# A change to a kernel

A Trainium2 kernel in raw Bass. Each change is traced through the code before it is run; then its result is given, and at the end why.

## The inputs

From the reference program:

~~~python
D_MODEL = 1024
BATCH = 1
SEQ = 256
DEPTH = 2
CTX_LEN = 256
GRID_W = 64
EPS = 1e-6
MLA_HEADS = 4
MLA_Q_RANK = 256
MLA_KV_RANK = 128
MLA_NOPE = 64
MLA_ROPE = 32
MLA_V = 64
ROPE_BASE = 10000.0
Q_BLOCK = 128
NA_HEADS = 4
NA_DIM = 64
NA_KR = 8
NA_KC = 16
ML_HEADS = 4
ML_QK = 64
ML_V = 128
ML_CHUNK = 128
N_EXPERTS = 16
D_EXPERT = 1024
EC_FACTOR = 2
MLA_W = MLA_HEADS * MLA_V
NA_W = NA_HEADS * NA_DIM
ML_W = ML_HEADS * ML_V
IN_SIZES = (MLA_Q_RANK, MLA_KV_RANK, MLA_ROPE,
            NA_W, NA_W, NA_W,
            ML_HEADS * ML_QK, ML_HEADS * ML_QK, ML_W, ML_W, 4 * ML_HEADS,
            3 * D_MODEL)
D_IN = sum(IN_SIZES)
kernel_name = 'hybrid_mla_natten_mlstm_ecmoe_diffusion'
_drawn_inputs = setup_inputs
def setup_inputs(seed: int = 0) -> dict:
    key = jax.random.key(seed)
    ks = iter(jax.random.split(key, 32))
    nrm = lambda shape, scale: jax.random.normal(next(ks), shape, jnp.float32) * scale
    L, D = DEPTH, D_MODEL
    f_bias = jnp.linspace(3.0, 6.0, ML_HEADS)
    gate_base = jnp.concatenate([jnp.zeros(ML_HEADS), f_bias, jnp.zeros(ML_HEADS), f_bias])
    return {
        'x': nrm((BATCH, SEQ, D), 1.0),
        'c': nrm((BATCH, D), 1.0),
        'ctx': nrm((BATCH, CTX_LEN, D), 1.0),
        'c_ctx': nrm((D,), 1.0),
        'w_mod': nrm((L, D, 6 * D), 0.5 * D ** -0.5),
        'b_mod': nrm((L, 6 * D), 0.02),
        'g_pre1': 1.0 + nrm((L, D), 0.02),
        'g_post1': 1.0 + nrm((L, D), 0.02),
        'g_pre2': 1.0 + nrm((L, D), 0.02),
        'g_post2': 1.0 + nrm((L, D), 0.02),
        'w_in': nrm((L, D, D_IN), D ** -0.5),
        'g_q': 1.0 + nrm((L, MLA_Q_RANK), 0.02),
        'g_kv': 1.0 + nrm((L, MLA_KV_RANK), 0.02),
        'w_uq': nrm((L, MLA_Q_RANK, MLA_HEADS, MLA_NOPE + MLA_ROPE), MLA_Q_RANK ** -0.5),
        'w_ukv': nrm((L, MLA_KV_RANK, MLA_HEADS, MLA_NOPE + MLA_V), MLA_KV_RANK ** -0.5),
        'rpb': nrm((L, NA_HEADS, 2 * NA_KR - 1, 2 * NA_KC - 1), 0.1),
        'b_ml_gates': gate_base + nrm((L, 4 * ML_HEADS), 0.1),
        'g_ml': 1.0 + nrm((L, ML_W), 0.02),
        'w_br_mla': nrm((L, MLA_W, D), MLA_W ** -0.5),
        'w_br_na': nrm((L, NA_W, D), NA_W ** -0.5),
        'w_br_ml': nrm((L, ML_W, D), ML_W ** -0.5),
        'w_out': nrm((L, D, D), D ** -0.5),
        'w_router': nrm((L, D, N_EXPERTS), D ** -0.5),
        'w_e1': nrm((L, N_EXPERTS, D, D_EXPERT), D ** -0.5),
        'w_e3': nrm((L, N_EXPERTS, D, D_EXPERT), D ** -0.5),
        'w_e2': nrm((L, N_EXPERTS, D_EXPERT, D), D_EXPERT ** -0.5),
    }
def setup_inputs(seed=0):
    import zlib
    import numpy as np
    out = dict(_drawn_inputs(seed))
    spreads = {}
    factors = {'g_post2': 3.091, 'g_q': 7.716, 'g_kv': 2.715, 'rpb': 5.281}
    for name, (base, spread) in spreads.items():
        noise = np.random.default_rng([zlib.crc32(name.encode()), seed]).standard_normal(out[name].shape)
        drawn = base * np.exp(spread * noise) if base else spread * noise
        out[name] = jnp.asarray(drawn.astype(out[name].dtype))
    for name, factor in factors.items():
        out[name] = (out[name] * factor).astype(out[name].dtype)
    return out
~~~

## The kernel

This version passes the check below. Parts that the changes do not touch are left out, as marked.

~~~python
from contextlib import ExitStack
import numpy as np
import concourse.bass as bass
from concourse import mybir
F32 = mybir.dt.float32
ALU = mybir.AluOpType
ACT = mybir.ActivationFunctionType
AX = mybir.AxisListType
P = 128
D = 1024
KD = D // P
CTX = 256
SEQ = 256
T = CTX + SEQ
EPS = 1e-6
NEG = -1e30
GRID_W = 64
HEADS = 4
# ... lines 19 to 21 left out
QK = NOPE + ROPE
NA_KR, NA_KC = 8, 16
RPB_R, RPB_C = 2 * NA_KR - 1, 2 * NA_KC - 1
ML_V = 128
N_EXP = 16
CAP = 32
GROUP = P // CAP
SLOTS = 8
# ... lines 30 to 44 left out
class Layer:
    def __init__(self, n):
        self.n = n
        self.streams = [0, 1] if n == 0 else [1]
# ... lines 49 to 52 left out
        self.ns = len(self.streams)
# ... lines 54 to 56 left out
        self.M = CAP * self.ns
        self.NT = P // self.M
        self.NW = D // self.NT
UNITS0, PAIRS0 = 32, 8
LAYER0 = dict(
    params_mg=16, params=64, wgp_ready=1, wuqr_ready=1, v_ones=1, rel_loaded=16 * 2 * HEADS, rel_mm=1, rel_turned=1, rel_ready=1,
    n1_rstd=4, n1_xn=4, n1_tr=KD, n1_lat=KD, n1_ctx=KD, n2_rstd=4, n2_xn=4, n2_tr=KD, n2_lat=KD, n2_ctx=KD,
    abs_f=1, log1p=1, rows_ready=1, rows_tr=1, cols_ready=1, sc_ready=HEADS, nm_ready=PAIRS0, e1_ready=4 * PAIRS0,
    exp_done=4 * PAIRS0, p_ready=PAIRS0, num_ready=2 * PAIRS0, num_used=2 * PAIRS0, head_rstd=1, hn_ready=1,
    hm_tr=HEADS, mlstm_out=HEADS, krw_ready=1, sq_ready=1, lowrank_ready=1, roped=1,
    attn_score=UNITS0, attn_max=UNITS0, attn_exp=UNITS0, attn_p=UNITS0, attn_tr=UNITS0, attn_pt=UNITS0,
# ... lines 68 to 74 stand in the diff
def before(name, l):
    return LAYER0[name] * l
def mod_steps(step):
# ... lines 78 to 99 left out
def ring_loads(layer):
    return [w for w in weight_loads(layer) if w[0] != "branch"]
# ... lines 102 to 106 left out
def _assign_banks():
    turn = 0
    for name in 2 * PROJECTIONS:
# ... lines 110 to 116 left out
        same = [i for i, c in enumerate(PROJECTION_BANK) if c == b]
        BANK_USED_BY.append(same[-1] if same else None)
        PROJECTION_BANK.append(b)
# ... lines 120 to 134 stand in the diff
        def sb(name, *shape):
            return stack.enter_context(nc.sbuf_tensor(name, [P, *shape], F32))
        sems = {}
        def sem(name):
            if name not in sems:
                sems[name] = stack.enter_context(nc.semaphore(name))
            return sems[name]
        layers = [Layer(0), Layer(1)]
        X = sb("X", 4, D)
        ring = sb("ring", SLOTS, SLOT)
# ... lines 145 to 172 left out
        def view(at, *dims):
            n = int(np.prod(dims))
            assert at + n <= ARENA, (at, dims)
            v = arena[:, at:at + n]
            if len(dims) == 1:
                return v
            names = "abcde"[:len(dims)]
            return v.rearrange(f"p ({' '.join(names)}) -> p {' '.join(names)}",
                               **{k: d for k, d in zip(names, dims)})
# ... lines 182 to 190 left out
        E = [view(14352 + 2048 * b, 4, T) for b in range(2)]
        rI, rF, rA, rS, rG = (view(18448 + 512 * b, T) for b in range(5))
        rM = rA
        R3 = view(21008, 3, T)
# ... lines 195 to 201 stand in the diff
        rs2 = view(13312, 2, T)
        qT = view(14336, HEADS, T)
        kT = view(16384, HEADS, T)
        vM = view(21520, 4, HEADS * 64)
        krt = view(9728, 2, SEQ)
        kr_a, kr_b = (krt[64:96, b, :] for b in range(2))
        qrt = view(12800, HEADS, SEQ)
# ... lines 209 to 211 left out
        early = [view(at, T) for at in (10240, 10752, 11264, 13824, 22544, 23056)]
# ... lines 213 to 218 left out
        tmp_m = view(20480, T)
        Ym = view(14336, 4, D)
        G1 = view(18432, 2, D)
# ... lines 222 to 249 stand in the diff
            return modT[:, l, vec // 2, k % 4, 2 * (vec % 2) + k // 4, s:s + 1]
        SH1, SC1, GT1, SH2, SC2, GT2 = range(6)
        def w_slot(n):
            return ring[:, n % SLOTS, :]
        landed = [sem(f"weights_landed_{i}") for i in range(SLOTS)]
        used = sem("weights_used")
# ... lines 256 to 258 left out
        def _(sp):
            sp.dma_start(vrow[0:8, :], c.rearrange("a (k p) -> (a k) p", p=P)).then_inc(small, 16)
            sp.dma_start(vrow[8:16, :], c_ctx.rearrange("(k p) -> k p", p=P)).then_inc(small, 16)
            sp.dma_start(vrow[16:20, :], g_q.rearrange("l (k p) -> (l k) p", p=P)).then_inc(small, 16)
            sp.dma_start(vrow[20:22, :], g_kv).then_inc(small, 16)
            sp.dma_start(vrow[22:30, :], g_ml.rearrange("l (k p) -> (l k) p", p=P)).then_inc(small, 16)
            sp.dma_start(rope_t[64:96, :, :], rope).then_inc(small, 16)
            for s, src in ((1, x), (0, ctx)):
                sp.dma_start(X[:, 2 * s:2 * s + 2, :], src.rearrange("a (c p) d -> p (a c) d", p=P)).then_inc(sem("x_loaded"), 16)
            def load(n, dst, src):
                if n >= SLOTS:
                    sp.wait_ge(used, n - SLOTS + 1)
                sp.dma_start(dst, src).then_inc(landed[n % SLOTS], 16)
            for l in range(2):
                n = BASE[l]
                for kind, lw, *a in weight_loads(l):
                    if kind == "branch":
                        jp = a[0]
                        if jp < 2:
                            sp.wait_ge(sem("attn_score"), before("attn_score", l) + len(layers[l].units) // 2 + 1)
                        else:
                            sp.wait_ge(sem("mg_branch"), before("mg_branch", l) + 6 * (jp - 1))
                        cols = slice(jp * BLK, (jp + 1) * BLK)
                        for k0, w in ((0, w_br_mla), (2, w_br_na), (4, w_br_ml)):
                            k1 = k0 + w.shape[1] // P
                            sp.dma_start(branches[jp % 2][:, k0:k1, :], w[lw, :, cols].rearrange("(k p) n -> p k n", p=P))\
                              .then_inc(sem(f"branch_landed_{jp % 2}"), 16)
                        continue
                    if kind == "mod":
                        load(n, w_slot(n), w_mod[lw, a[1] * P:(a[1] + 1) * P, a[0] * SLOT:(a[0] + 1) * SLOT])
                    elif kind == "in":
                        load(n, w_slot(n)[:, 0:KD * a[1]].rearrange("p (k n) -> p k n", k=KD),
                             w_in[lw, :, a[0]:a[0] + a[1]].rearrange("(k p) n -> p k n", p=P))
                    else:
# ... lines 293 to 307 stand in the diff
            sp.wait_ge(sem("out_stored"), 32)
        @block.gpsimd
        def _(pool):
            done = [0]
            def own(ins):
                done[0] += 1
                ins.then_inc(sem("pool_own"), 1)
# ... lines 315 to 345 left out
            def mod_rows_wait():
                pool.wait_ge(sem("mod_rows_loaded"), rows_loaded[0])
                pool.nop().then_inc(sem("mod_rows_ready"), 1)
# ... lines 349 to 388 left out
            def gates_weights(l):
# ... lines 390 to 393 left out
                for d in range(2):
                    for f in range(2):
                        at = (2 * d + f) * HEADS
# ... lines 397 to 408 left out
            def rel_bias(l):
                pool.wait_ge(sem("mlstm_out"), before("mlstm_out", l) + HEADS)
                for r in range(2):
                    for h in range(HEADS):
                        at = ((l * HEADS + h) * RPB_R + NA_KR - 1 - 2 - r) * RPB_C + NA_KC - GRID_W
# ... lines 414 to 416 left out
                half = NA_KC // 2
# ... lines 418 to 424 left out
                pool.nop().then_inc(sem("rel_ready"), 1)
            mod_rows_wait()
            for l in range(2):
                for f in range(2):
                    for d in range(2):
                        p0 = 64 * f + 32 * d
                        at = (2 * d + f) * HEADS
# ... lines 432 to 440 left out
            for l, L in enumerate(layers):
                pool.wait_ge(sem("x_post1"), before("x_post1", l) + L.nt)
                pool.memset(Ya[:, :, :], 0.0).then_inc(sem("ya_added"), 1)
# ... lines 444 to 446 left out
                pool.wait_ge(sem("routed"), before("routed", l) + 2 * L.ns)
                if l == 0:
                    pool.wait_ge(sem("logits"), 1)
                    router_load(1)
                for si in range(L.ns):
                    for c2 in range(2):
# ... lines 453 to 464 stand in the diff
                    rel_bias(1)
        @block.tensor
        def _(pe):
            taken = [0]
            def next_slot():
                n = taken[0]
                taken[0] += 1
                pe.wait_ge(landed[n % SLOTS], 16 * uses(n))
                return w_slot(n)
            def transpose(o, i, n):
                return pe.transpose(o, i, ident[0:n, 0:n])
            def mod_product(o, k):
# ... lines 477 to 480 left out
                mm.then_inc(used, 1)
# ... lines 482 to 490 left out
            def mod_turn(o):
# ... lines 492 to 494 left out
                if o:
                    pe.wait_ge(sem("mod_col"), o)
# ... lines 497 to 537 left out
            for l, L in enumerate(layers):
# ... lines 539 to 771 left out
                for t in L.chunks:
                    for nb in range(D // BLK):
                        if o >= 6:
                            pe.wait_ge(sem("wo_taken"), before("wo_taken", l) + o - 5)
                        for k in range(KD):
                            mm = pe.matmul(ps[:, o % 6, 0:BLK], merged[:, k, t * P:(t + 1) * P], wo[nb][:, k, :],
                                           start=k == 0, stop=k == KD - 1)
                            if k == 0 and t == L.chunks[-1] and nb:
                                mm.then_inc(used, 1)
                        mm.then_inc(sem("wo_ready"), 1)
                        o += 1
                    if t == L.chunks[0]:
                        if l == 0:
                            mod_turn(3)
                        pe.wait_ge(sem("mod_col"), 6 if l else 4)
                        spread_gate(1)
                pe.wait_ge(sem("wo_ready"), before("wo_ready", l) + o)
                pe.nop().then_inc(used, 1)
# ... lines 790 to 802 left out
                for c2 in range(2):
                    for si, s in enumerate(L.streams):
                        t = 2 * s + c2
                        at = (c2 * L.ns + si) * N_EXP
# ... lines 807 to 812 left out
                for c2 in range(2):
                    mm = transpose(ps[0:R, 2, c2 * P:(c2 + 1) * P],
                                   aff[:, c2 * L.ns:(c2 + 1) * L.ns, :].rearrange("p s e -> p (s e)"), P)
                mm.then_inc(sem("affT_tr"), 1)
                if l == 0:
                    pe.wait_ge(sem("mod_col"), 5)
                spread_gate(2)
                pe.wait_ge(sem("rank_ready"), before("rank_ready", l) + 1)
                for c2 in range(2):
                    mm = transpose(ps[:, 3, 32 * c2:32 * c2 + R], csum[0:R, c2 * P:(c2 + 1) * P], R)
# ... lines 823 to 893 stand in the diff
            def own(ins):
                done[0] += 1
                ins.then_inc(sem("act_own"), 1)
                act.wait_ge(sem("act_own"), done[0])
            def copy(o, i):
                return act.activation(o, i, ACT.Copy)
            def rstd(o, i, n):
                own(act.activation(o, i, ACT.Ln, bias=eps_t[:, 0:1], scale=1.0 / n))
                return act.activation(o, o, ACT.Exp, scale=-0.5)
            def exp_ln():
                act.preload_act_table_set("natural_log_exp_and_others")
            def mod_cols(o):
# ... lines 906 to 908 left out
                copy(modT[:, l, g, :, :, :], src).then_inc(sem("mod_col"), 1)
            def norm_stat(which, t, junk):
                own(act.activation(junk, X[:, t, :], ACT.Square, accum_out=stat[:, t:t + 1]))
                rstd(stat[:, t:t + 1], stat[:, t:t + 1], D).then_inc(sem(f"n{which}_rstd"), 1)
            def norm_ctx(l, which, dst):
                n = f"n{which}"
                sc, sh = ((SC1, SH1), (SC2, SH2))[which - 1]
                for k in range(KD):
                    act.wait_ge(sem(f"{n}_tr"), before(f"{n}_tr", l) + k + 1)
                    act.activation(dst[:, k, 0:CTX], ps[:, k % 2, 0:CTX], ACT.Identity, bias=mod_col(l, sh, k, 0),
                                   scale=mod_col(l, sc, k, 0)).then_inc(sem(f"{n}_ctx"), 1)
# ... lines 920 to 926 left out
            def took(ins):
                ins.then_inc(sem("proj_taken"), 1)
# ... lines 929 to 931 left out
            act.activation(vrow[0:16, :], vrow[0:16, :], ACT.Silu).then_inc(sem("vrow_ready"), 1)
# ... lines 933 to 935 left out
            for s, at in ((1, 0), (0, 8)):
                ins = copy(cT[:, :, s:s + 1], vcol[:, at:at + 8].rearrange("p (k a) -> p k a", a=1))
            ins.then_inc(sem("vcol_ready"), 1)
            exp_ln()
            for l, L in enumerate(layers):
# ... lines 941 to 949 left out
                    act.wait_ge(sem("mod_col"), 1)
# ... lines 951 to 955 left out
                for p0, row in ((0, rI), (64, rF)):
                    act.activation(row[p0:p0 + 32, :], b[p0:p0 + 32, :], ACT.Identity, bias=bml[p0:p0 + 32, l:l + 1])
                    ins = act.activation(row[p0 + 32:p0 + 64, :].rearrange("p (s t) -> p s t", s=2)[:, :, ::-1],
                                         b[p0 + 32:p0 + 64, :].rearrange("p (s t) -> p s t", s=2), ACT.Identity,
                                         bias=bml[p0 + 32:p0 + 64, l:l + 1])
# ... lines 961 to 991 left out
                for t in L.chunks:
                    for h in range(HEADS):
                        ins = act.activation(E[0][:, t, 0:ML_V], hml[:, t, h, :], ACT.Square,
# ... lines 995 to 1011 left out
                for b2 in range(2):
                    ins = copy(kr[:, :, :, b2, :], w[:, :, :, 1 - b2, :])
# ... lines 1014 to 1028 left out
                scale = float(np.float32(QK) ** np.float32(-0.5))
# ... lines 1030 to 1073 left out
                def gate_rows_taken(which, G):
                    for si, s in enumerate(L.streams):
                        for half in range(2):
                            act.wait_ge(sem(f"g{which}_ready"), before(f"g{which}_ready", l) + 2 * si + half + 1)
                            copy(G[:, s, 512 * half:512 * half + 512], ps[:, gate_bank(which, 2 * si + half), :]).then_inc(sem(f"g{which}_taken"), 1)
                def post_stat(which, t, Y, junk):
                    own(act.activation(junk, Y[:, t, :], ACT.Square, accum_out=stat[:, 40 + t:41 + t]))
                    rstd(stat[:, 40 + t:41 + t], stat[:, 40 + t:41 + t], D).then_inc(sem(f"post{which}_rstd"), 1)
                o = 0
                for j, t in enumerate(L.chunks):
                    for nb in range(4):
                        act.wait_ge(sem("wo_ready"), before("wo_ready", l) + o + 1)
                        copy(Ym[:, t, nb * BLK:(nb + 1) * BLK], ps[:, o % 6, 0:BLK]).then_inc(sem("wo_taken"), 1)
# ... lines 1087 to 1101 left out
                copy(lgT[:, tq], ps[:, 0, tq]).then_inc(sem("lgT_ready"), 1)
                act.wait_ge(sem("lg_shift"), before("lg_shift", l) + 1)
                act.activation(lg[:, 0:2 * L.ns, :], lg[:, 0:2 * L.ns, :], ACT.Exp).then_inc(sem("lg_exp"), 1)
                if l == 0:
# ... lines 1106 to 1134 stand in the diff
            done = [0]
            def own(ins):
                done[0] += 1
                ins.then_inc(sem("dve_own"), 1)
                dve.wait_ge(sem("dve_own"), done[0])
            def mod_row(o):
                l, g = MOD_GROUPS[o]
                dst = mod_tmp[:, :] if g == 0 else gate_rows[:, 2 * l + g - 1, :]
                dve.wait_ge(used, mod_loaded(o))
                dve.wait_ge(sem("mod_rows_ready"), o + 1)
                own(dve.tensor_tensor(dst, ps[:, 6, :], b_row[:, :], ALU.add))
                dve.scalar_tensor_tensor(out=dst, in0=dst, scalar=one_add[:, g:g + 1], in1=g_row[:, :],
                                         op0=ALU.add, op1=ALU.mult).then_inc(sem("mod_row"), 1)
            def norm_rows(l, which, j, t, dst):
# ... lines 1149 to 1153 left out
                dve.tensor_scalar(a, b, stat[:, t:t + 1], None, ALU.mult).then_inc(sem(f"{n}_xn"), 1)
            def norm_lat(l, which, hdst):
                n = f"n{which}"
                sc, sh = ((SC1, SH1), (SC2, SH2))[which - 1]
                for k in range(KD):
                    dve.wait_ge(sem(f"{n}_tr"), before(f"{n}_tr", l) + k + 1)
                    dve.tensor_scalar(hdst[:, k, CTX:T], ps[:, 2 + k % 2, 0:SEQ], mod_col(l, sc, k, 1), mod_col(l, sh, k, 1),
                                      ALU.mult, ALU.add).then_inc(sem(f"{n}_lat"), 1)
            dve.wait_ge(sem("consts_ready"), 1)
            for l, L in enumerate(layers):
# ... lines 1164 to 1166 left out
                if l == 0:
                    mod_row(0)
                    dve.wait_ge(sem("mod_col"), 1)
# ... lines 1170 to 1174 left out
                dve.scalar_tensor_tensor(out=rA[fg, :], in0=rF[fg, :], scalar=-1.0, in1=rF[fg, :],
                                         op0=ALU.mult, op1=ALU.max).then_inc(sem("abs_f"), 1)
# ... lines 1177 to 1185 left out
                for d in range(2):
# ... lines 1187 to 1194 left out
                    ins = dve.tensor_scalar(natural(R3[:, 2, :]), plain(rM), -1.0, None, ALU.mult)
# ... lines 1196 to 1209 left out
                def weigh(u):
                    h, d = L.pairs[u]
                    dve.wait_ge(sem("sc_ready"), before("sc_ready", l) + h + 1)
                    for s in range(4):
# ... lines 1214 to 1218 left out
                        ins = dve.tensor_tensor(e, sc, e, ALU.mult)
                    ins.then_inc(sem("p_ready"), 1)
                def head_out(u):
                    h, d = L.pairs[u]
                    r = 32 * d + h
                    for pi in range(nt // 2):
# ... lines 1225 to 1234 left out
                        for ti in range(2):
                            hh = hml[:, ta + ti, h, :]
                            if d == 0:
                                ins = dve.tensor_scalar(hh, b[:, ti, 0:ML_V], stat[:, 48 + ti:49 + ti], None, ALU.mult)
                            else:
                                ins = dve.scalar_tensor_tensor(out=hh, in0=b[:, ti, 0:ML_V], scalar=stat[:, 48 + ti:49 + ti],
# ... lines 1241 to 1258 left out
                for h in range(HEADS):
                    dve.wait_ge(sem("hm_tr"), before("hm_tr", l) + h + 1)
                    at = COL_GML + 4 * l + h
# ... lines 1262 to 1273 left out
                for c2 in range(2):
                    at = COL_GQ + 2 * l + c2
# ... lines 1276 to 1318 left out
                for u in range(24):
                    jp, m, half = u // 6, (u // 2) % 3, u % 2
# ... lines 1321 to 1325 left out
                    else:
# ... lines 1327 to 1329 left out
                        ins = dve.tensor_tensor(dst, dst, tmp_m[:, tq], ALU.add)
# ... lines 1331 to 1338 left out
                def post(which, j, t, Y, G, tmp):
                    s = t // 2
                    if t % 2 == 0:
                        dve.wait_ge(sem(f"g{which}_taken"), before(f"g{which}_taken", l) + 2 * L.streams.index(s) + 2)
# ... lines 1343 to 1345 left out
                    dve.tensor_tensor(X[:, t, :], X[:, t, :], tmp, ALU.add).then_inc(sem(f"x_post{which}"), 1)
# ... lines 1347 to 1355 left out
                ns = L.ns
# ... lines 1357 to 1363 left out
                dve.tensor_tensor(lgs, lgp, per_token(52), ALU.add).then_inc(sem("lg_shift"), 1)
# ... lines 1365 to 1367 left out
                dve.tensor_tensor(af, lgs, per_token(60), ALU.mult).then_inc(sem("aff_ready"), 1)
# ... lines 1369 to 1373 left out
                own(dve.tensor_scalar(msk[0:R, :], wk[0][0:R, :], 0.0, None, ALU.is_lt))
                own(dve.tensor_tensor_scan(out=affT[0:R, :], data0=ones[0:R, 0:1].to_broadcast([R, SEQ]), data1=msk[0:R, :],
                                           initial=0.0, op0=ALU.mult, op1=ALU.add))
                own(dve.tensor_tensor(csum[0:R, :], affT[0:R, :], msk[0:R, :], ALU.mult))
                dve.tensor_scalar(csum[0:R, :], csum[0:R, :], -1.0, None, ALU.add).then_inc(sem("rank_ready"), 1)
                dve.wait_ge(sem("rank_tr"), before("rank_tr", l) + 1)
                own(dve.tensor_copy(pmT[:, :, 0:R], ps[:, 3, 0:64].rearrange("p (c r) -> p c r", c=2)[:, :, 0:R]))
                io = iota[:, :].rearrange("p (a j) -> p a j", a=1).to_broadcast([P, N_EXP, CAP])
                for si in range(ns):
                    for c2 in range(2):
# ... lines 1384 to 1419 stand in the diff
                    dve.wait_ge(sem("x_post2"), 4)
def uses(n):
    return n // SLOTS + 1
def mod_loaded(o):
    l = 1 if o == 5 else 0
    return BASE[l] + ring_loads(l).index(("mod", *MOD_GROUPS[o], KD - 1)) + 1
# ... lines 1426 to 1443 left out
def paired(b):
    return slice(2 * P * (b // 2) + b % 2, 2 * P * (b // 2) + 2 * P, 2)
def y_piece(L, j):
    return (j % 2, (j // 2) * L.NW) if L.ns == 2 else (0, j * L.NW)
# ... lines 1448 to 1468 left out
~~~

## The check

Each version is built for the chip and then run in the instruction-level simulator with its race detector on. The run must end, and the outputs must be finite and agree with the reference within bounds. A version can fail by a data race, a semaphore race, a deadlock, NaN or inf, wrong values, a read of memory that it has not written, or a refusal by the build. The simulator fills memory that was never written with NaN and refuses most reads of bytes that still belong to an earlier tile. The race detector takes semaphore waits and drains, with what follows from them, as order. Queue order serves between TensorE's matmuls and transposes, except in the row-tile case below; on another engine it does not order a compute instruction's write after an earlier compute instruction's read, whatever the distance. It also counts as data races, when nothing orders them, two engines on one PSUM bank and 32-partition quadrant, reads included; two matmuls from different row tiles of one tiling mode into one bank and quadrant; and two Pool instructions in which different Q7 cores both read or both write the same 16 partitions, the cores being counted from each operand's start partition. A wait on an engine's compute instruction covers its earlier compute instructions. Most reads of SBUF or PSUM bytes last written under another tensor's name are refused, padding included.

## Change 1, to the kernel above

~~~diff
--- before.py
+++ after.py
@@ -68,7 +68,7 @@
     attn_v=UNITS0 // 2, attn_o=UNITS0 // 2, mg_gate=18, mg_sig=24, mg_branch=24, mg_used=24, merged=KD,
     wo_ready=16, wo_taken=16, g1_ready=4, g1_taken=4, g2_ready=4, g2_taken=4, post1_rstd=4, post2_rstd=4,
     x_post1=4, x_post2=4, logit_parts=1, lgT_ready=1, logits=1, lg_shift=1, lg_exp=1, aff_ready=1, affT_tr=1, rank_ready=1, rank_tr=1,
-    routed=4, gathered=16, staged=4, gt_tr=4, gt_ready=4, xs_lat=8, xs_ctx=8, silu=N_EXP,
+    routed=4, weighted=1, gathered=16, gt_tr=4, gt_ready=4, xs_lat=8, xs_ctx=8, silu=N_EXP,
     hid_ready=N_EXP, hid_tr=N_EXP, hidT_ready=N_EXP, y_taken=N_EXP,
     scattered=32, ya_added=33,
 )
@@ -120,15 +120,20 @@
 _assign_banks()
 def pj_index(l, name):
     return l * len(PROJECTIONS) + PROJECTIONS.index(name)
-EXP_LOADS = 12
-LOOP_LOADS = GROUP * EXP_LOADS
-LOOPS = N_EXP // GROUP
+GROUPS = N_EXP // GROUP
+EXPERT_LOADS = []
+for _e in range(N_EXP + 1):
+    if _e < N_EXP:
+        EXPERT_LOADS += [(_e, m, q) for m in range(2) for q in range(4)]
+    if _e:
+        EXPERT_LOADS += [(_e - 1, 2, q) for q in range(4)]
 BASE = []
 _n = 0
 for _l in range(2):
     BASE.append(_n)
-    _n += len(ring_loads(_l)) + LOOPS * LOOP_LOADS
-LOOP_BASE = [BASE[l] + len(ring_loads(l)) for l in range(2)]
+    _n += len(ring_loads(_l)) + len(EXPERT_LOADS)
+def expert_load(l, e, m, q):
+    return BASE[l] + len(ring_loads(l)) + EXPERT_LOADS.index((e, m, q))
 def backbone(nc, x, c, ctx, c_ctx, w_mod, b_mod, g_pre1, g_post1, g_pre2, g_post2, w_in, g_q, g_kv, w_uq, w_ukv,
              rpb, b_ml_gates, g_ml, w_br_mla, w_br_na, w_br_ml, w_out, w_router, w_e1, w_e3, w_e2, rope, out):
     with ExitStack() as stack:
@@ -195,7 +200,7 @@
         gcol = view(22544, 4, 64)
         enm = view(22800, 4, 64)
         xn1 = view(12304, 4, D)
-        junk1 = view(21056, D)
+        junk1 = view(10240, D)
         cq = view(10240, 2, T)
         ckv = view(11264, T)
         sq = view(11776, 3, T)
@@ -222,28 +227,27 @@
         tmp1 = view(20480, D)
         junk_y = view(21504, D)
         xn2 = view(0, 4, D)
-        G2 = view(18944, 2, D)
         Ssel = view(4096, 2, 2, 512)
         Sg = view(6144, 2, 2, 512)
         h2T = view(8192, KD, T)
-        XST = view(8192, KD, GROUP, 64)
-        stg = view(10240, 2, 2, P)
-        GT = view(10752, 2, SEQ)
-        Yg = view(11264, 2, D)
-        Ya = view(13312, 4, D)
-        sgh = view(17408, 512)
-        hid = view(17920, 512)
-        hidT = view(18432, 512)
+        XST = [view(8192 + 2048 * b, KD, GROUP, 64) for b in range(2)]
+        Yg = view(12288, 2, D)
+        Ya = view(14336, 4, D)
+        sgh = view(18432, 512)
+        hid = view(18944, 512)
+        hidT = view(19456, 512)
+        G2 = view(19968, 2, D)
         tmp2 = view(9216, D)
         junk2 = view(8192, D)
-        aff = view(20992, 4, N_EXP)
-        lg = view(21056, 4, N_EXP)
-        affT = view(21120, SEQ)
-        lgT = view(21376, T)
-        wk = [view(21376 + 256 * b, SEQ) for b in range(2)]
-        msk = view(21888, SEQ)
-        csum = view(22144, SEQ)
-        pmT = view(22400, 2, 32)
+        aff = view(22016, 4, N_EXP)
+        lg = view(22080, 4, N_EXP)
+        affT = view(22144, SEQ)
+        lgT = view(22400, T)
+        wk = [view(22400 + 256 * b, SEQ) for b in range(2)]
+        GT = view(22400, 2, SEQ)
+        msk = view(22912, SEQ)
+        csum = view(23168, SEQ)
+        pmT = view(23424, 2, 32)
         ps = stack.enter_context(nc.psum_tensor("ps", [P, 8, 512], F32))
         COL_C, COL_GQ, COL_GKV, COL_GML = 0, 16, 20, 22
         def mod_col(l, vec, k, s):
@@ -293,15 +297,10 @@
                         load(n, w_slot(n).rearrange("p (k n) -> p k n", k=KD),
                              w_out[lw, :, a[0] * BLK:(a[0] + 1) * BLK].rearrange("(k p) n -> p k n", p=P))
                     n += 1
-                with sp.Fori(0, LOOPS) as i:
-                    for e in range(GROUP):
-                        for m, w in enumerate((w_e1, w_e3, w_e2)):
-                            we = w[l].rearrange("(i e) (q p k) n -> i e q p (k n)", e=GROUP, q=4, p=P)
-                            for q in range(4):
-                                n = LOOP_BASE[l] + e * EXP_LOADS + m * 4 + q
-                                sp.wait_ge(used, i * LOOP_LOADS + (n - SLOTS + 1))
-                                sp.dma_start(w_slot(n), we[bass.ds(i, 1), e, q].rearrange("i p m -> p (i m)"))\
-                                  .then_inc(landed[n % SLOTS], 16)
+                for e, m, q in EXPERT_LOADS:
+                    w = (w_e1, w_e3, w_e2)[m][l, e].rearrange("(q p k) n -> q p (k n)", q=4, p=P)
+                    load(n, w_slot(n), w[q])
+                    n += 1
             for s in range(2):
                 sp.wait_ge(sem("x_post2"), before("x_post2", 1) + s + 1)
                 sp.dma_start(out[0, s * P:(s + 1) * P, :], X[:, 2 + s, :]).then_inc(sem("out_stored"), 16)
@@ -453,12 +452,7 @@
                         g_ = aff[:, c2 * L.ns + si, :].rearrange("p (e j) -> p e j", j=1).to_broadcast([P, N_EXP, CAP])
                         own(pool.tensor_tensor(Sg[:, si, c2, :].rearrange("p (e j) -> p e j", e=N_EXP),
                                                Ssel[:, si, c2, :].rearrange("p (e j) -> p e j", e=N_EXP), g_, ALU.mult))
-                with pool.Fori(0, LOOPS) as i:
-                    pool.wait_ge(sem("gathered"), before("gathered", l) + i * (2 * L.ns) + 1)
-                    for si in range(L.ns):
-                        for c2 in range(2):
-                            ins = pool.tensor_copy(stg[:, si, c2, :], Sg[:, si, c2, bass.ds(i * P, P)])
-                    ins.then_inc(sem("staged"), 1)
+                pool.nop().then_inc(sem("weighted"), 1)
                 if l == 0:
                     gates_weights(1)
                     v_ones(1)
@@ -823,71 +817,99 @@
                 mm.then_inc(sem("rank_tr"), 1)
                 pe.wait_ge(sem("g2_taken"), before("g2_taken", l) + 2 * L.ns)
                 M, NT, NW = L.M, L.NT, L.NW
-                NB_ = 4 * L.ns
-                with pe.Fori(0, LOOPS) as i:
-                    pe.wait_ge(sem("ya_added"), before("ya_added", l) + i * NB_ + 1)
-                    for si, s in enumerate(L.streams):
-                        pe.wait_ge(sem("routed"), before("routed", l) + 2 * (si + 1))
-                        for k in range(KD):
-                            for c2 in range(2):
-                                mm = pe.matmul(ps[:, 2 * si + k // 4, (k % 4) * P:(k % 4 + 1) * P],
-                                               xn2[:, 2 * s + c2, k * P:(k + 1) * P],
-                                               Ssel[:, si, c2, bass.ds(i * P, P)], start=c2 == 0, stop=c2 == 1)
-                            if k % 4 == 3:
-                                mm.then_inc(sem("gathered"), 1)
-                    for e in range(GROUP):
-                        def slot(j):
-                            n = LOOP_BASE[l] + e * EXP_LOADS + j
-                            pe.wait_ge(landed[n % SLOTS], i * (16 * LOOP_LOADS // SLOTS) + 16 * uses(n))
-                            return w_slot(n).rearrange("p (k n) -> p k n", k=2)
-                        b0 = 2 * (e % 2)
-                        for m in range(2):
-                            for q in range(4):
-                                if e == 0 and m == 0 and q % 2 == 0:
-                                    pe.wait_ge(sem("xs_lat"), before("xs_lat", l) + 2 * i + (q // 2 + 1))
-                                    if L.ns == 2:
-                                        pe.wait_ge(sem("xs_ctx"), before("xs_ctx", l) + 2 * i + (q // 2 + 1))
-                                w = slot(4 * m + q)
-                                for k in range(2):
-                                    kk = 2 * q + k
-                                    for j in range(NT):
-                                        mm = pe.matmul(ps[M * j:M * j + M, b0 + m, 0:NW], XST[:, kk, e, 0:M],
-                                                       w[:, k, j * NW:(j + 1) * NW], start=kk == 0, stop=kk == KD - 1)
-                                mm.then_inc(used, 1)
-                        pe.wait_ge(sem("hid_ready"), before("hid_ready", l) + i * GROUP + (e + 1))
-                        nb = NW // P
-                        for b in range(nb):
-                            mm = transpose(ps[:, 4 + e % 2, b * P:(b + 1) * P], hid[:, paired(b)], P)
-                        mm.then_inc(sem("hid_tr"), 1)
-                        pe.wait_ge(sem("hidT_ready"), before("hidT_ready", l) + i * GROUP + (e + 1))
-                        if e >= 2:
-                            pe.wait_ge(sem("y_taken"), before("y_taken", l) + i * GROUP + (e - 1))
-                        for q in range(4):
-                            w = slot(8 + q)
-                            for k in range(2):
-                                kk = 2 * q + k
-                                lhs = hidT[:, (kk % nb) * P + (kk // nb) * M:(kk % nb) * P + (kk // nb) * M + M]
-                                for j in range(NT):
-                                    mm = pe.matmul(ps[M * j:M * j + M, 6 + e % 2, 0:NW], lhs,
-                                                   w[:, k, j * NW:(j + 1) * NW], start=kk == 0, stop=kk == KD - 1)
-                            mm.then_inc(used, 1)
-                        if e == 0:
-                            pe.wait_ge(sem("staged"), before("staged", l) + i + 1)
-                            for si in range(L.ns):
+                nb, NB_ = NW // P, 4 * L.ns
+                def gather(g):
+                    if g >= 2:
+                        pe.wait_ge(sem("ya_added"), before("ya_added", l) + 1 + NB_ * (g - 1))
+                    for b in range(2):
+                        for si, s in enumerate(L.streams):
+                            for i in range(4):
+                                k = 4 * b + i
                                 for c2 in range(2):
-                                    mm = transpose(ps[:, 5, (2 * si + c2) * P:(2 * si + c2 + 1) * P], stg[:, si, c2, :], P)
-                            mm.then_inc(sem("gt_tr"), 1)
-                            pe.wait_ge(sem("gt_ready"), before("gt_ready", l) + i + 1)
-                    pe.wait_ge(sem("y_taken"), before("y_taken", l) + i * GROUP + GROUP)
+                                    mm = pe.matmul(ps[:, 4 + 2 * s + b, i * P:(i + 1) * P], xn2[:, 2 * s + c2, k * P:(k + 1) * P],
+                                                   Ssel[:, si, c2, g * P:(g + 1) * P], start=c2 == 0, stop=c2 == 1)
+                            mm.then_inc(sem("gathered"), 1)
+                def turn_gates(g):
+                    if g == 0:
+                        pe.wait_ge(sem("weighted"), before("weighted", l) + 1)
+                    last = 2 * min(g + 2, GROUPS)
+                    pe.wait_ge(sem("xs_lat"), before("xs_lat", l) + last)
+                    if L.ns == 2:
+                        pe.wait_ge(sem("xs_ctx"), before("xs_ctx", l) + last)
+                    for si in range(L.ns):
+                        for c2 in range(2):
+                            mm = transpose(ps[:, 4, (2 * si + c2) * P:(2 * si + c2 + 1) * P],
+                                           Sg[:, si, c2, g * P:(g + 1) * P], P)
+                    mm.then_inc(sem("gt_tr"), 1)
+                def scatter(g):
+                    pe.wait_ge(sem("y_taken"), before("y_taken", l) + (g + 1) * GROUP)
+                    pe.wait_ge(sem("gt_ready"), before("gt_ready", l) + g + 1)
+                    pe.wait_ge(sem("ya_added"), before("ya_added", l) + 1 + NB_ * g)
                     for o in range(NB_):
                         si, c2, half = o // 4, (o // 2) % 2, o % 2
                         if o >= 4:
-                            pe.wait_ge(sem("ya_added"), before("ya_added", l) + i * NB_ + (o - 4 + 2))
-                        pe.matmul(ps[:, o % 4, :], GT[:, si, c2 * P:(c2 + 1) * P], Yg[:, si, half * 512:(half + 1) * 512],
+                            pe.wait_ge(sem("ya_added"), before("ya_added", l) + NB_ * g + (o - 4 + 2))
+                        pe.matmul(ps[:, 4 + o % 4, :], GT[:, si, c2 * P:(c2 + 1) * P], Yg[:, si, half * 512:(half + 1) * 512],
                                   start=True, stop=True).then_inc(sem("scattered"), 1)
-                taken[0] += LOOPS * LOOP_LOADS
+                def expert_in(e, m):
+                    for q in range(4):
+                        if e % GROUP == 0 and m == 0:
+                            x_at = 2 * (e // GROUP) + q // 2 + 1
+                            pe.wait_ge(sem("xs_lat"), before("xs_lat", l) + x_at)
+                            if L.ns == 2:
+                                pe.wait_ge(sem("xs_ctx"), before("xs_ctx", l) + x_at)
+                        w = next_slot().rearrange("p (k n) -> p k n", k=2)
+                        if q == 0 and e:
+                            if m == 0:
+                                pe.wait_ge(sem("silu"), before("silu", l) + e)
+                            else:
+                                pe.wait_ge(sem("hid_ready"), before("hid_ready", l) + e)
+                        for k in range(2):
+                            kk = 2 * q + k
+                            for j in range(NT):
+                                mm = pe.matmul(ps[M * j:M * j + M, m, 0:NW], XST[e // GROUP % 2][:, kk, e % GROUP, 0:M],
+                                               w[:, k, j * NW:(j + 1) * NW], start=kk == 0, stop=kk == KD - 1)
+                        mm.then_inc(used, 1)
+                def turn_units(e):
+                    pe.wait_ge(sem("hid_ready"), before("hid_ready", l) + e + 1)
+                    for b in range(nb):
+                        mm = transpose(ps[:, 2, b * P:(b + 1) * P], hid[:, paired(b)], P)
+                    mm.then_inc(sem("hid_tr"), 1)
+                def expert_out(e):
+                    pe.wait_ge(sem("hidT_ready"), before("hidT_ready", l) + e + 1)
+                    if e:
+                        pe.wait_ge(sem("y_taken"), before("y_taken", l) + e)
+                    for q in range(4):
+                        w = next_slot().rearrange("p (k n) -> p k n", k=2)
+                        for k in range(2):
+                            kk = 2 * q + k
+                            lhs = hidT[:, (kk % nb) * P + (kk // nb) * M:(kk % nb) * P + (kk // nb) * M + M]
+                            for j in range(NT):
+                                mm = pe.matmul(ps[M * j:M * j + M, 3, 0:NW], lhs,
+                                               w[:, k, j * NW:(j + 1) * NW], start=kk == 0, stop=kk == KD - 1)
+                        mm.then_inc(used, 1)
+                pe.wait_ge(sem("ya_added"), before("ya_added", l) + 1)
+                pe.wait_ge(sem("routed"), before("routed", l) + 2 * L.ns)
+                gather(0)
+                for e in range(N_EXP + 1):
+                    if e < N_EXP:
+                        expert_in(e, 0)
+                    if e:
+                        turn_units(e - 1)
+                    g, at = divmod(e, GROUP)
+                    if at == 1 and g:
+                        scatter(g - 1)
+                    if at == 2 and g + 1 < GROUPS:
+                        gather(g + 1)
+                    if at == 3:
+                        turn_gates(g)
+                    if e < N_EXP:
+                        expert_in(e, 1)
+                    if e:
+                        expert_out(e - 1)
+                scatter(GROUPS - 1)
                 if l == 0:
-                    pe.wait_ge(sem("ya_added"), 8 * LOOPS + 1)
+                    pe.wait_ge(sem("ya_added"), 8 * GROUPS + 1)
         @block.scalar
         def _(act):
             done = [0]
@@ -1106,29 +1128,38 @@
                     mod_cols(4)
                 gate_rows_taken(2, G2)
                 act.preload_act_table(ACT.Silu)
-                M, NT, NW = L.M, L.NT, L.NW
-                with act.Fori(0, LOOPS) as i:
-                    if L.ns == 2:
-                        for k in range(KD):
-                            if k % 4 == 0:
-                                act.wait_ge(sem("gathered"), before("gathered", l) + i * 4 + (k // 4 + 1))
-                            ins = act.activation(XST[:, k, :, 0:CAP],
-                                                 ps[:, k // 4, (k % 4) * P:(k % 4 + 1) * P].rearrange("p (e j) -> p e j", e=GROUP),
-                                                 ACT.Identity, bias=mod_col(l, SH2, k, 0), scale=mod_col(l, SC2, k, 0))
-                            if k % 4 == 3:
-                                ins.then_inc(sem("xs_ctx"), 1)
-                    for e in range(GROUP):
-                        act.wait_ge(used, i * LOOP_LOADS + (LOOP_BASE[l] + e * EXP_LOADS + 4))
-                        act.activation(sgh[:, 0:NW], ps[:, 2 * (e % 2), 0:NW], ACT.Silu).then_inc(sem("silu"), 1)
-                        act.wait_ge(sem("hid_tr"), before("hid_tr", l) + i * GROUP + (e + 1))
-                        copy(hidT[:, 0:NW], ps[:, 4 + e % 2, 0:NW]).then_inc(sem("hidT_ready"), 1)
-                        if e == 0:
-                            act.wait_ge(sem("gt_tr"), before("gt_tr", l) + i + 1)
-                            copy(GT[:, 0:L.ns, :], ps[:, 5, 0:256 * L.ns].rearrange("p (s t) -> p s t", s=L.ns))\
-                                .then_inc(sem("gt_ready"), 1)
+                NW = L.NW
+                def gathered_ctx(g):
+                    for k in range(KD):
+                        b, i = divmod(k, 4)
+                        if i == 0:
+                            act.wait_ge(sem("gathered"), before("gathered", l) + 4 * g + 2 * b + 1)
+                        ins = act.activation(XST[g % 2][:, k, :, 0:CAP],
+                                             ps[:, 4 + b, i * P:(i + 1) * P].rearrange("p (e j) -> p e j", e=GROUP),
+                                             ACT.Identity, bias=mod_col(l, SH2, k, 0), scale=mod_col(l, SC2, k, 0))
+                        if i == 3:
+                            ins.then_inc(sem("xs_ctx"), 1)
+                if L.ns == 2:
+                    gathered_ctx(0)
+                for e in range(N_EXP + 1):
+                    if e < N_EXP:
+                        act.wait_ge(used, expert_load(l, e, 0, 3) + 1)
+                        if e:
+                            act.wait_ge(sem("hid_ready"), before("hid_ready", l) + e)
+                        act.activation(sgh[:, 0:NW], ps[:, 0, 0:NW], ACT.Silu).then_inc(sem("silu"), 1)
+                    if e:
+                        act.wait_ge(sem("hid_tr"), before("hid_tr", l) + e)
+                        copy(hidT[:, 0:NW], ps[:, 2, 0:NW]).then_inc(sem("hidT_ready"), 1)
+                    g, at = divmod(e, GROUP)
+                    if at == 2 and g + 1 < GROUPS and L.ns == 2:
+                        gathered_ctx(g + 1)
+                    if at == 3:
+                        act.wait_ge(sem("gt_tr"), before("gt_tr", l) + g + 1)
+                        copy(GT[:, 0:L.ns, :], ps[:, 4, 0:256 * L.ns].rearrange("p (s t) -> p s t", s=L.ns))\
+                            .then_inc(sem("gt_ready"), 1)
                 exp_ln()
                 for j, t in enumerate(L.chunks):
-                    act.wait_ge(sem("ya_added"), before("ya_added", l) + 4 * L.ns * (LOOPS - 1) + 2 * (j + 1) + 1)
+                    act.wait_ge(sem("ya_added"), before("ya_added", l) + 4 * L.ns * (GROUPS - 1) + 2 * (j + 1) + 1)
                     post_stat(2, t, Ya, junk2)
         @block.vector
         def _(dve):
@@ -1384,36 +1415,46 @@
                         s_ = Ssel[:, si, c2, :].rearrange("p (e j) -> p e j", e=N_EXP)
                         pm = pmT[:, c2, si * N_EXP:(si + 1) * N_EXP].rearrange("p (e j) -> p e j", j=1)
                         dve.tensor_tensor(s_, io, pm.to_broadcast([P, N_EXP, CAP]), ALU.is_equal).then_inc(sem("routed"), 1)
-                M, NT, NW = L.M, L.NT, L.NW
-                NB_ = 4 * ns
-                dve.wait_ge(sem("ya_added"), before("ya_added", l) + 1)
-                with dve.Fori(0, LOOPS) as i:
-                    so = ns - 1
+                NW, NB_ = L.NW, 4 * ns
+                def gathered_lat(g):
                     for k in range(KD):
-                        if k % 4 == 0:
-                            dve.wait_ge(sem("gathered"), before("gathered", l) + i * (2 * ns) + (2 * so + k // 4 + 1))
-                        ins = dve.tensor_scalar(XST[:, k, :, so * CAP:(so + 1) * CAP],
-                                                ps[:, 2 * so + k // 4, (k % 4) * P:(k % 4 + 1) * P].rearrange("p (e j) -> p e j", e=GROUP),
+                        b, i = divmod(k, 4)
+                        if i == 0:
+                            dve.wait_ge(sem("gathered"), before("gathered", l) + ns * (2 * g + b + 1))
+                        ins = dve.tensor_scalar(XST[g % 2][:, k, :, (ns - 1) * CAP:ns * CAP],
+                                                ps[:, 6 + b, i * P:(i + 1) * P].rearrange("p (e j) -> p e j", e=GROUP),
                                                 mod_col(l, SC2, k, 1), mod_col(l, SH2, k, 1), ALU.mult, ALU.add)
-                        if k % 4 == 3:
+                        if i == 3:
                             ins.then_inc(sem("xs_lat"), 1)
-                    for e in range(GROUP):
-                        dve.wait_ge(sem("silu"), before("silu", l) + i * GROUP + (e + 1))
-                        dve.wait_ge(used, i * LOOP_LOADS + (LOOP_BASE[l] + e * EXP_LOADS + 8))
-                        dve.tensor_tensor(hid[:, 0:NW], sgh[:, 0:NW], ps[:, 2 * (e % 2) + 1, 0:NW], ALU.mult)\
-                            .then_inc(sem("hid_ready"), 1)
-                        dve.wait_ge(used, i * LOOP_LOADS + (LOOP_BASE[l] + (e + 1) * EXP_LOADS))
-                        for j in range(4):
-                            si, at = y_piece(L, j)
-                            ins = dve.tensor_copy(Yg[e * CAP:(e + 1) * CAP, si, at:at + NW],
-                                                  ps[j * CAP:(j + 1) * CAP, 6 + e % 2, 0:NW])
-                        ins.then_inc(sem("y_taken"), 1)
+                def scatter_add(g):
                     for o in range(NB_):
                         si, c2, half = o // 4, (o // 2) % 2, o % 2
                         y = Ya[:, 2 * L.streams[si] + c2, half * 512:(half + 1) * 512]
-                        dve.wait_ge(sem("scattered"), before("scattered", l) + i * NB_ + (o + 1))
-                        dve.tensor_tensor(y, y, ps[:, o % 4, :], ALU.add).then_inc(sem("ya_added"), 1)
-                dve.wait_ge(sem("ya_added"), before("ya_added", l) + NB_ * LOOPS + 1)
+                        dve.wait_ge(sem("scattered"), before("scattered", l) + g * NB_ + (o + 1))
+                        dve.tensor_tensor(y, y, ps[:, 4 + o % 4, :], ALU.add).then_inc(sem("ya_added"), 1)
+                dve.wait_ge(sem("ya_added"), before("ya_added", l) + 1)
+                gathered_lat(0)
+                for e in range(N_EXP + 1):
+                    g, at = divmod(e, GROUP)
+                    if at == 1 and g:
+                        scatter_add(g - 1)
+                    if at == 2 and g + 1 < GROUPS:
+                        gathered_lat(g + 1)
+                    if e < N_EXP:
+                        dve.wait_ge(sem("silu"), before("silu", l) + e + 1)
+                        dve.wait_ge(used, expert_load(l, e, 1, 3) + 1)
+                        dve.tensor_tensor(hid[:, 0:NW], sgh[:, 0:NW], ps[:, 1, 0:NW], ALU.mult)\
+                            .then_inc(sem("hid_ready"), 1)
+                    if e:
+                        ee = (e - 1) % GROUP
+                        dve.wait_ge(used, expert_load(l, e - 1, 2, 3) + 1)
+                        for j in range(4):
+                            si, at = y_piece(L, j)
+                            ins = dve.tensor_copy(Yg[ee * CAP:(ee + 1) * CAP, si, at:at + NW],
+                                                  ps[j * CAP:(j + 1) * CAP, 3, 0:NW])
+                        ins.then_inc(sem("y_taken"), 1)
+                scatter_add(GROUPS - 1)
+                dve.wait_ge(sem("ya_added"), before("ya_added", l) + NB_ * GROUPS + 1)
                 for j, t in enumerate(L.chunks):
                     post(2, j, t, Ya, G2, tmp2)
                 if l == 0:
~~~

### Trace

1. Inventory, in the diff's order.
- `LAYER0`: `weighted=1` replaces `staged=4`.
- Load order: `EXPERT_LOADS` and `expert_load` replace the loop constants; `BASE` is recomputed.
- `junk1` moves from 21056 to 10240.
- Views: `XST` doubles; `stg` goes; `GT`, `Yg`, `Ya`, `sgh`, `hid`, `hidT`, `G2`, `aff` to `pmT` move.
- SP: unrolled loads on `used` and `landed`.
- Pool: staging loop removed, one `nop` increments `weighted`.
- PE: `gather` (banks 4 to 7), `expert_in` (0, 1), `turn_units` (2), `expert_out` (3), `turn_gates` (4), `scatter` (4 to 7).
- ACT and DVE: matching consumers, unrolled.

2. Do ring counts agree? Iteration 0 appends 8 loads, iterations 1 to 15 append 12 each, iteration 16 appends 4: 8+180+4 = 192, which is the old 4*48. PE takes (e,0), (e,1), then (e-1,2), the list's order. Load n waits `used` at n-7, and each slot increments `used` once. `expert_load(l, e, 1, 3) + 1` is therefore the count after that matmul group. The slot's earlier DMA was consumed before its successor is issued, so no increments mix on `landed`.

3. Gather 0. PE first waits `ya_added` +1 and `routed` +2*ns. Layer 0 increments `gathered` as (b0,s0), (b0,s1), (b1,s0), (b1,s1). ACT waits 4g+2b+1 (1, 3); DVE waits 2(2g+b+1) (2, 4). Layer 1 has s=1 only, banks 6 and 7, and DVE waits 1, 2 and reads `6 + b`. These match. Layer 1 `XST` columns 0:32 are written and `0:M` with M=32 is read.

4. Does a later gather overwrite unread banks? Gather 1 runs at e=2; expert 0 waited for `xs_lat` 2 and `xs_ctx` 2 at q=2. Gather 2 at e=6 waits `ya_added` 1+NB_, the end of scatter-add 0, which runs at e=5. Gather 3 at e=10 waits 1+2*NB_. `XST[0]` is rewritten only after `gathered` of gather 2, behind experts 0 to 3 in PE order. Closed by those waits.

5. Bank 4 in `turn_gates`. At e=3, `last` is 4, so both engines have drained gathers 0 and 1. At e=15, `last` is 8. ACT copies bank 4 to `GT`; `scatter(g)` waits `gt_ready` g+1. The `GT` rewrite waits for `gt_tr`, issued behind the previous scatter's matmuls. `GT` shares 22400 with `wk` and `lgT`, whose last uses precede `routed`. `Sg` is complete at `weighted`, because every `own` wait precedes the `nop`.

6. Single-buffered expert tiles. Bank 0: `expert_in(e,0)` waits `silu` e. Bank 1: waits `hid_ready` e. Bank 2: `turn_units(e)` follows `expert_out(e-1)`, which waited `hidT_ready` e. Bank 3: `expert_out(e)` waits `y_taken` e. `sgh` waits `hid_ready` e on ACT. `hid` e is written after `used` of (e,1,3), behind the transpose of `hid` e-1. `hidT` is rewritten after `hid_tr`, behind the matmuls that read it. All close.

7. Cycle check at e=5. PE: `expert_in(5,0)` needs `silu` 5, from ACT at e=4. `turn_units(4)` needs `hid_ready` 5, from DVE at e=4. Then `scatter(0)` needs `y_taken` 4, made in DVE iteration 4, and `gt_ready` 1. DVE iteration 5 starts with `scatter_add(0)` and needs only those. Outputs 4 to 7 wait one add at a time. At e=16 no group branch fires, `expert_out(15)` runs, then `scatter(3)` follows. No cycle. `Yg` for expert 4 is written after `scatter_add(0)`, hence after its PE readers.

8. Layout by address: `XST` 8192 to 12288, `Yg` to 14336, `Ya` to 18432, `sgh` to 18944, `hid` to 19456, `hidT` to 19968, `G2` to 22016, `aff` 22016, `lg` 22080, `affT` 22144, `GT` 22400, `msk` 22912, `csum` 23168, `pmT` 23424 to 23488. The old `early` view already reaches 23568, so the assertion holds. `Ya` now covers exactly `Ym`; the memset waits all of `x_post1`. `G2` overlaps `G1` and `tmp1`, but its gate spread follows `affT_tr`, after block 1's post. Closed.

9. `junk1`: why moved? In layer 1, ACT's `norm_stat` writes it while DVE may still read `G2`, now 19968 to 22016; the old 21056 would collide. At 10240 to 11264 the tail of layer 0 has `XST[1]`, read by PE before the last scatter. ACT waited `ya_added` for the last group, so that reader is done. `junk2` ends at 9216 and `tmp2` at 10240, both clear.

10. Does anything else live at 10240 during norm 1? Values with a ones column have size 4*4*129 = 2064, and 10240+2064 = 12304, exactly where `xn1` starts; 12304+2048 = 14352, where `E` starts. The 16 odd floats of `xn1`'s address fit such a tile just below it. Were the pair below `xn1` in the other order, the tile would run 8192 to 10256 and still meet `junk1`. The view itself is in left-out lines.

11. Who writes that tile's ones? Pool, by `v_ones(1)`, called after the `weighted` increment and `gates_weights(1)` at layer 0's end; its body and waits are left out. In the old layout 10240 to 12304 held `stg`, `GT` and part of `Yg`, so a wait on the end of scattering would be needed there, and nothing about `norm_stat`, since `junk1` lay at 21056. `junk2` and `tmp2` stopping at 10240, and `xn1` starting at 12304, are what a ones write running beside post 2 and norm 1 needs. With `junk1` at 10240, ACT's `ACT.Square` would write the same bytes, and no printed wait orders it against Pool in either layer. If Pool wrote first, the squares would also replace ones. A hidden wait on `n1_rstd` would close this; none is printed.

12. Removed Pool waits: the loop waited on `gathered` before `gates_weights(1)` and `v_ones(1)`. They may now start once `weighted` is raised, earlier than before. Their own waits are left out; `rel_bias(1)` still waits `mlstm_out`.

13. Operand rules: the transposes write fp32 to banks 2 and 4, inside 512 columns. ACT and DVE read PSUM with one PSUM input each; Pool touches none. In `gathered_lat`, `mod_col` scalars are pointer scalars as before. Nothing refuses.

14. Weighing: the pipeline closes by its semaphores on every bank and buffer traced. The one serious doubt is `junk1` at 10240 against the ones written by Pool, resting on address arithmetic and not on a printed view. If it holds, the detector would report an unordered ACT and Pool write before any value is compared. The forecast leans narrowly to a data race; should the hidden view lie elsewhere, or `v_ones` wait for norm 1, the version would pass.

Verdict before the run: it fails with a data race (chance of passing: 45 in 100).

### Result

The version passed the check. It also gave the right result on a Trainium2 chip.

## Why change 1 passed

A near version failed with a data race:

~~~text
PsumBankConflict: PSUM bank conflict (core 0): Activation READ(ps) and the earlier DVE READ(ps) both use PSUM bank 4, partitions 0-31, and nothing orders them: the earlier instruction is DVE instruction #398 and engine Activation is only synchronized with DVE instructions through #396.
[cut]
~~~

From that version to this one (the hunks that bear on the fault; 2 others are left out):

~~~diff
--- before.py
+++ after.py
@@ -818,22 +818,20 @@
                 pe.wait_ge(sem("g2_taken"), before("g2_taken", l) + 2 * L.ns)
                 M, NT, NW = L.M, L.NT, L.NW
-                nb, NB_, batches = NW // P, 4 * L.ns, 2 * L.ns
+                nb, NB_ = NW // P, 4 * L.ns
                 def gather(g):
                     if g >= 2:
                         pe.wait_ge(sem("ya_added"), before("ya_added", l) + 1 + NB_ * (g - 1))
-                    for b in range(batches):
-                        per = KD // batches
-                        for i in range(per):
-                            k = per * b + i
-                            for si, s in enumerate(L.streams):
-                                at = (i * L.ns + si) * P
+                    for b in range(2):
+                        for si, s in enumerate(L.streams):
+                            for i in range(4):
+                                k = 4 * b + i
                                 for c2 in range(2):
-                                    mm = pe.matmul(ps[:, 4 + b, at:at + P], xn2[:, 2 * s + c2, k * P:(k + 1) * P],
+                                    mm = pe.matmul(ps[:, 4 + 2 * s + b, i * P:(i + 1) * P], xn2[:, 2 * s + c2, k * P:(k + 1) * P],
                                                    Ssel[:, si, c2, g * P:(g + 1) * P], start=c2 == 0, stop=c2 == 1)
-                        mm.then_inc(sem("gathered"), 1)
+                            mm.then_inc(sem("gathered"), 1)
                 def turn_gates(g):
                     if g == 0:
                         pe.wait_ge(sem("weighted"), before("weighted", l) + 1)
-                    last = batches * min(g + 2, GROUPS)
+                    last = 2 * min(g + 2, GROUPS)
                     pe.wait_ge(sem("xs_lat"), before("xs_lat", l) + last)
                     if L.ns == 2:
@@ -1131,14 +1129,14 @@
                 gate_rows_taken(2, G2)
                 act.preload_act_table(ACT.Silu)
-                NW, batches = L.NW, 2 * L.ns
+                NW = L.NW
                 def gathered_ctx(g):
                     for k in range(KD):
-                        b, i = divmod(k, 2)
+                        b, i = divmod(k, 4)
                         if i == 0:
-                            act.wait_ge(sem("gathered"), before("gathered", l) + batches * g + b + 1)
+                            act.wait_ge(sem("gathered"), before("gathered", l) + 4 * g + 2 * b + 1)
                         ins = act.activation(XST[g % 2][:, k, :, 0:CAP],
-                                             ps[:, 4 + b, 2 * i * P:(2 * i + 1) * P].rearrange("p (e j) -> p e j", e=GROUP),
+                                             ps[:, 4 + b, i * P:(i + 1) * P].rearrange("p (e j) -> p e j", e=GROUP),
                                              ACT.Identity, bias=mod_col(l, SH2, k, 0), scale=mod_col(l, SC2, k, 0))
-                        if i == 1:
+                        if i == 3:
                             ins.then_inc(sem("xs_ctx"), 1)
                 if L.ns == 2:
@@ -1418,16 +1416,14 @@
                         pm = pmT[:, c2, si * N_EXP:(si + 1) * N_EXP].rearrange("p (e j) -> p e j", j=1)
                         dve.tensor_tensor(s_, io, pm.to_broadcast([P, N_EXP, CAP]), ALU.is_equal).then_inc(sem("routed"), 1)
-                NW, NB_, batches = L.NW, 4 * ns, 2 * ns
+                NW, NB_ = L.NW, 4 * ns
                 def gathered_lat(g):
-                    per = KD // batches
                     for k in range(KD):
-                        b, i = divmod(k, per)
+                        b, i = divmod(k, 4)
                         if i == 0:
-                            dve.wait_ge(sem("gathered"), before("gathered", l) + batches * g + b + 1)
-                        at = (i * ns + ns - 1) * P
+                            dve.wait_ge(sem("gathered"), before("gathered", l) + ns * (2 * g + b + 1))
                         ins = dve.tensor_scalar(XST[g % 2][:, k, :, (ns - 1) * CAP:ns * CAP],
-                                                ps[:, 4 + b, at:at + P].rearrange("p (e j) -> p e j", e=GROUP),
+                                                ps[:, 6 + b, i * P:(i + 1) * P].rearrange("p (e j) -> p e j", e=GROUP),
                                                 mod_col(l, SC2, k, 1), mod_col(l, SH2, k, 1), ALU.mult, ALU.add)
-                        if i == per - 1:
+                        if i == 3:
                             ins.then_inc(sem("xs_lat"), 1)
                 def scatter_add(g):
~~~

In layer 0 both ScalarE and VectorE drain each gather with no wait between them, so the bank map decides. PE writes `ps[:, 4 + 2 * s + b, i * P:(i + 1) * P]`: context goes to banks 4 and 5, latent to 6 and 7. `gathered_ctx` reads `4 + b` and `gathered_lat` reads `6 + b`. The rule is in the check's text and in the Trainium skill's PSUM page: two engines on one bank and 32-partition quadrant collide, even read against read and at disjoint columns.

The near version packed both streams side by side in bank `4 + b`. Both engines then waited for the same `gathered` count and read that bank. The message names Activation READ and DVE READ on bank 4. The likely pair is one read from `gathered_ctx` and one from `gathered_lat`, since both start at bank 4 there.

Later reuse also holds. `gather` for g ≥ 2 waits `ya_added` at `1 + NB_ * (g - 1)`. `turn_gates` waits on both `xs_lat` and `xs_ctx`. For the last `turn_gates`, after `scatter(2)`, the cover is `expert_out(13)`: it waits for `y_taken` 13, which DVE raises after `scatter_add(2)`. The `GT` copy then waits for `gt_tr`. The passing run and the chip result agree with this.

The trace in hindsight. Step 14 went wrong, resting on step 11. Step 11 said "ACT's `ACT.Square` would write the same bytes", but the place of Pool's ones was built from `10240+2064 = 12304` and gaps between views. No printed line puts that tile there, and neither `v_ones` nor its waits are printed. The run reports no such race, so the forecast should not have rested on it.

Step 3 did not ask the question the near version answers. It matched the counts and named banks 6 and 7 for layer 1, but never said that in layer 0 the two readers run together and need different banks. `4 + 2 * s + b` against `4 + b` and `6 + b` shows that they have them.

Step 5 closed bank 4 on gather drains alone ("at e=15, `last` is 8"). It left out DVE's scatter reads before the last `turn_gates`, which the `y_taken` wait in `expert_out` covers. The other counts recompute correctly.

To carry over. When two engines drain one batch of PSUM results in parallel, write down the bank each reads at the same semaphore count, and check every reuse of a bank against its last reader. Disjoint columns of one bank do not separate them.
